# A change to a kernel

A Trainium2 kernel in raw Bass. Each change is traced through the code before it is run; then its result is given, and at the end why.

## The inputs

From the reference program:

~~~python
D_MODEL = 1024
BATCH = 1
SEQ = 512
DEPTH = 1
D_MIX = D_MODEL
C_CONV = D_MIX // 2
C_POOL = D_MIX - C_CONV
CONV_HEADS = 8
CONV_WIDTH = 31
POOL_WINDOWS = (2, 4, 8, 16)
N_POOL_GROUPS = len(POOL_WINDOWS)
POOL_GROUP = C_POOL // N_POOL_GROUPS
D_IN = 2 * C_CONV + C_POOL
D_FF = ((8 * D_MODEL // 3 + 255) // 256) * 256
RMS_EPS = 1e-6
LN_EPS = 1e-5
DEPTH_2 = 2
CHUNK = 64
Q_BLOCK = 128
N_A_LAYERS = DEPTH_2 // 2
N_B_LAYERS = DEPTH_2 - N_A_LAYERS
HEAD_DIM = 64
FOX_HEADS = D_MODEL // HEAD_DIM
DIFF_HEADS = D_MODEL // (2 * HEAD_DIM)
DIFF_V_DIM = 2 * HEAD_DIM
D_FF_2 = 2816
CONV_WIDTH_2 = 3
ROPE_THETA = 10000.0
RMS_EPS_2 = 1e-5
DN_ALPHA = (2 * DEPTH_2) ** 0.25
DN_BETA = (8 * DEPTH_2) ** -0.25
_drawn_inputs = setup_inputs
def setup_inputs(seed=0):
    out = dict(first_inputs(seed))
    for name, value in second_inputs(seed + 1).items():
        if name != "x":
            out[name + "_2"] = value
    return out
def setup_inputs(seed=0):
    import zlib
    import numpy as np
    out = dict(_drawn_inputs(seed))
    spreads = {}
    factors = {'b_in': 5.846, 'ln_b': 5.491, 'b_subln_g_2': 8.0, 'ffn_conv_b_2': 6.331}
    for name, (base, spread) in spreads.items():
        noise = np.random.default_rng([zlib.crc32(name.encode()), seed]).standard_normal(out[name].shape)
        drawn = base * np.exp(spread * noise) if base else spread * noise
        out[name] = __import__('jax').numpy.asarray(drawn.astype(out[name].dtype))
    for name, factor in factors.items():
        out[name] = (out[name] * factor).astype(out[name].dtype)
    return out
~~~

## The kernel

This version passes the check below. Parts that the changes do not touch are left out, as marked.

~~~python
from contextlib import ExitStack, contextmanager
import numpy as np
import concourse.bass as bass
from concourse import mybir
P = 128
S = 512
D = 1024
DT = D // P
QT = S // P
C_CONV = 512
CT = C_CONV // P
TAPS = 31
# ... lines 13 to 16 left out
HEAD = 64
FOX_HEADS = D // HEAD
CHUNK = 64
KEYS = S - P
# ... lines 21 to 24 left out
UNITS = DT
# ... lines 26 to 34 left out
AX_X = mybir.AxisListType.X
OPEN = 1
# ... lines 37 to 42 left out
STAGES = {}
# ... lines 44 to 48 left out
    STAGES[_name] = (_item, _turn)
# ... lines 50 to 85 left out
class Nth:
# ... lines 87 to 92 left out
    def times(self, m, k=0):
        return Nth(self.base * m + k, self.it, self.per * m)
    def n(self, k=0):
        return self.base + k if isinstance(self.it, int) else self.it * self.per + (self.base + k)
    def slot(self, size):
        assert self.per % size == 0
        return self.base % size
    def round(self, size, k=0):
        if isinstance(self.it, int):
            return self.base // size + k
        assert self.per % size == 0
        return self.it * (self.per // size) + (self.base // size + k)
class Chain:
    def __init__(self, eng, sem):
        self.eng, self.sem, self.count, self.it, self.per = eng, sem, 0, None, 0
    def did(self, ins):
        ins.then_inc(self.sem, 1)
        self.count += 1
    def sync(self, but=0):
        if self.it is None:
            self.eng.wait_ge(self.sem, self.count - but)
        else:
            self.eng.wait_ge(self.sem, self.it * self.per + self.count)
    def link(self, ins):
        self.did(ins)
        self.sync()
    @contextmanager
    def loop(self, times, per, first=0):
# ... lines 121 to 125 left out
        self.count, self.it = start + per * (times - first), None
def two_blocks(nc, A, out):
    ctx = ExitStack()
    with ctx:
        def sb(name, shape, dt=F32, stack=None):
            return (stack or ctx).enter_context(nc.sbuf_tensor(name, shape, dt))
        def pb(name, dt=F32):
            return ctx.enter_context(nc.psum_tensor(name, [P, 512], dt))
        def sem(name):
            return ctx.enter_context(nc.semaphore(name))
# ... lines 136 to 149 left out
        identr = sb("identr", [P, P], F32R)
        ident = identr.bitcast(F32)
        masks = sb("masks", [P, 2, P], F32R)
        work = sb("work", [P, 6, S])
        small = sb("small", [P, 108])
# ... lines 155 to 186 left out
        hid = sb("hid", [P, 2, S], stack=ffn)
        ffn.close()
        att = ExitStack()
        VH = sb("VH", [P, 2, S], F32R, stack=att)
        VL = sb("VL", [P, 2, S], F32R, stack=att)
        PTH = sb("PTH", [P, 2, QT * KEYS + S - P], F32R, stack=att)
        PTL = sb("PTL", [P, 2, QT * KEYS + S - P], F32R, stack=att)
        OH = sb("OH", [P, DT, S], F32R, stack=att)
        OL = sb("OL", [P, DT, S], F32R, stack=att)
        pmap = sb("pmap", [P, 4, S], stack=att)
        fox = ExitStack()
        wf, wf_h, wf_l = (x.rearrange("p (k h) -> p k h", h=FOX_HEADS)
                          for x in (pmap[:, 0, 0:DT * FOX_HEADS], PTH[:, 0, 0:DT * FOX_HEADS], PTL[:, 0, 0:DT * FOX_HEADS]))
        QX = sb("QX", [P, 2, 2, S], F32R, stack=fox)
        QB = sb("QB", [P, 2, 2, S], F32R, stack=fox)
        KX = sb("KX", [P, 2, S], F32R, stack=fox)
# ... lines 203 to 211 stand in the diff
        att.close()
        vt = work[:, 0, :]
        rot_sin = work[:, 1, :]
        qk = work[:, 2, :]
# ... lines 216 to 221 stand in the diff
        g_row, b_row = (last_rows[:, 2 * i:2 * i + 2, :].rearrange("p a s -> p (a s)") for i in range(2))
        shift_rows = [last_rows[:, 4 + i, :] for i in range(4)]
        x_last = work[:, 4, :]
        lam_row = [small[0:1, 40:42], small[0:1, 42:44], small[0:1, 44:45]]
        bank = [pb("bank0"), pb("bank1")]
        sc = [pb("score0"), pb("score1")]
# ... lines 228 to 230 left out
        wide_rstd, wide_mean = [sc[0], tb[0]], [sc[1], tb[1]]
        halves_of = [bank, ob]
        banks = bank + ob + sc
        y_bank = [sc[1], tb[1], tb[1], ob[0], ob[0], sc[1], sc[1], bank[0]]
# ... lines 235 to 245 left out
        bank_read = sems("bank_read", 2)
# ... lines 247 to 281 left out
        h_lo = sems("h_lo", 2)
        g_act = sem("g_act")
        ff_lin = sems("ff_lin", 2)
        gate_done = sem("gate_done")
        gate_a, gate_b = sem("gate_a"), sem("gate_b")
# ... lines 287 to 293 stand in the diff
        v_hi = sem("v_hi")
        qk_hi = sem("qk_hi")
        qk_lo = sem("qk_lo")
        s_done = sems("s_done", 2)
# ... lines 298 to 339 left out
        def rows_of_map(m):
            return [slice(HEAD * h + 32 * m, HEAD * h + 32 * m + 32) for h in range(2)]
# ... lines 342 to 345 left out
        def first_unit(u):
            return isinstance(u.it, int) and u.base == 0
# ... lines 348 to 353 left out
        def weave_units(Fori, part, apart=0):
            part(Nth(0), None)
            part(Nth(1), Nth(0))
            with Fori(0, (UNITS - 2) // 2 - apart) as it:
                for j in range(2):
                    part(Nth(2 + j, it, 2), Nth(1 + j, it, 2))
            for u in range(UNITS - 2 * apart, UNITS):
                part(Nth(u), Nth(u - 1))
            part(None, Nth(UNITS - 1))
        block = ctx.enter_context(nc.Block())
        @block.sync
        def _(sp):
# ... lines 366 to 387 left out
            for name, (r, n) in ROWS0.items():
                if name == "g_mix":
                    continue
                src = A[name]
                if len(src.shape) == 1:
                    src = src.rearrange("(t p) -> t p", p=P)
                else:
                    src = src.rearrange("l (t p) -> (l t) p", p=P)
# ... lines 396 to 437 left out
            def pack_k(u):
                turn = STAGES["qkv1"][1] + 4 * u + 1
                sp.wait_ge(bank_read[1], turn // 2 + 1)
                for e in range(2):
                    r = slice(HEAD * e, HEAD * e + HEAD)
                    sp.dma_start(KX[0:HEAD, e, :].bitcast(F32), part_l[1][r, :].bitcast(F32)).then_inc(k_packed[e], 16)
                    sp.dma_start(KX[HEAD:P, e, :].bitcast(F32), part_h[1][r, :].bitcast(F32)).then_inc(k_packed[e], 16)
                    sp.dma_start(KB[0:HEAD, e, :].bitcast(F32), part_h[1][r, :].bitcast(F32)).then_inc(k_packed[e], 16)
            def pack_bias(u):
                if u == 0:
                    sp.wait_ge(cc_ready, 2)
                else:
                    for c in range(2):
                        sp.wait_ge(s_done[c], 4 * u)
                for e in range(2):
                    for lo in range(2):
                        h = 32 * lo + 2 * u + e
                        sp.dma_start(KB[HEAD + lo:HEAD + lo + 1, e, :].bitcast(F32), CC[h:h + 1, :].bitcast(F32)).then_inc(k_packed[e], 16)
            def fox_load(u, j):
                g = Nth(STAGES["qkv1"][0] + 4 * u + j)
                c = j if j < 2 else 2
                src = a_in[:, :, c * D + u * P:c * D + (u + 1) * P]
# ... lines 460 to 463 left out
            def load_gates():
                sp.wait_ge(item_done, STAGES["qkv1"][0])
                sp.dma_start(wf[:, :, :], a_in[:, :, 3 * D:3 * D + FOX_HEADS]).then_inc(wf_in, 16)
                sp.dma_start(small[0:FOX_HEADS, 48:49], A["a_b_f_2"].rearrange("o h -> h o")).then_inc(wf_in, 16)
            for n in range(4 * UNITS + 8):
# ... lines 469 to 483 left out
                elif n >= 4 * UNITS:
                    c = n - 4 * UNITS
# ... lines 486 to 488 left out
            def halves_in(g, lower, upper):
                sp.wait_ge(w_lo, g.times(2).n(2 * (1 - RAW)))
                sp.dma_start(raw[:, g.slot(RAW), :, 0:HEAD], lower).then_inc(first_map[g.slot(RAW)], 16)
                sp.dma_start(raw[:, g.slot(RAW), :, HEAD:P], upper).then_inc(w_landed[g.slot(RAW)], 16)
            def diff_load(u, j):
                g = Nth(STAGES["qkv2"][0] + 4 * u + j)
                if j < 2:
                    w = (b_q, kv_w[:, :, 0:D])[j]
                    halves_in(g, w[:, :, u * HEAD:(u + 1) * HEAD], w[:, :, D // 2 + u * HEAD:D // 2 + (u + 1) * HEAD])
                else:
                    load(g, kv_w[:, 4 * (j - 2):4 * (j - 1), D + u * P:D + (u + 1) * P], 4)
# ... lines 500 to 514 stand in the diff
                for b in range(4):
                    r = 0 if b >= 2 else 32
                    sp.dma_start(rope[32 * b:32 * b + 32, 1, :], A["rope"][1][r:r + 32, :]).then_inc(rope_in, 16)
                sp.dma_start(lamr[:, :], A["b_lambda_2"].rearrange("o a d -> o (a d)")).then_inc(rope_in, 16)
            for n in range(4 * UNITS + 8):
# ... lines 520 to 522 left out
                if n < 4 * UNITS:
                    diff_load(*divmod(n, 4))
                else:
                    c = n - 4 * UNITS
                    g, w = Nth(STAGES["out2"][0] + c), b_out[:, :, c * P:(c + 1) * P]
                    load(g, w)
                if 0 <= u < UNITS and j == 0:
# ... lines 530 to 532 left out
            sp.wait_ge(item_done, STAGES["down2"][0])
            sp.dma_start(g_row, A["ln_ffn_g_2"][1:2, :].broadcast_to([P, D])).then_inc(rows_wide, 16)
            sp.dma_start(b_row, A["ln_ffn_b_2"][1:2, :].broadcast_to([P, D])).then_inc(rows_wide, 16)
            ov = out[0].rearrange("(q p) d -> p q d", p=P)
            for i, n in enumerate(Y_ORDER):
                q, half = divmod(n, 2)
                sp.wait_ge(y_done, i + 1)
                sp.dma_start(ov[:, q, half * S:(half + 1) * S], yout[:, n, :]).then_inc(y_out, 16)
            sp.wait_ge(y_out, 16 * 2 * QT)
        @block.gpsimd
        def _(pool):
            own = Chain(pool, gv)
            def low(g, kt=DT, turned=False, of=range(2), count=1):
                s = g.slot(SLOTS)
                for half in of:
# ... lines 548 to 552 left out
                    pool.wait_ge(w_hi, g.times(2).n(half + 1) if len(of) == 2 else count)
                    pool.tensor_tensor(wl, x, wh, ALU.subtract).then_inc(w_lo, 1)
# ... lines 555 to 566 left out
            pool.memset(masks[:, :, :].bitcast(F32), 0.0).then_inc(consts, 1)
# ... lines 568 to 571 left out
            pool.memset(masks[0:CHUNK, 1, CHUNK:P].bitcast(F32), MASKED).then_inc(consts, 1)
# ... lines 573 to 580 left out
            def lows_of_halves(m, follower):
                for h in range(2):
                    c = slice(h * HALF, (h + 1) * HALF)
                    for t, n in TILES_OF_HALF:
                        src = pairs_of[(DT * h + t) // 2 % 3][:, t % 2:t % 2 + n, :] if m == 1 else xres[:, t:t + n, c]
# ... lines 586 to 598 left out
            def pooled(i):
# ... lines 600 to 602 left out
                src, d, side = ppad[:, i, :], 1, 0
                while d < w:
                    dst = psums[:, side, :]
                    own.link(pool.tensor_tensor(dst[:, PAD:], src[:, PAD:], src[:, PAD - d:PAD + S - d], ALU.add))
                    src, d, side = dst, 2 * d, 1 - side
# ... lines 608 to 610 left out
            for n in range(12):
# ... lines 612 to 625 left out
                if n == 9:
                    pool.wait_ge(u_hi, 1)
                    pool.tensor_tensor(u_l[:, :], upad[:, PE_TILE, :], u_h[:, :].bitcast(F32), ALU.subtract).then_inc(u_lo, 1)
            def mixed_low(i):
                pool.wait_ge(pool_hi, i + 1)
                pool.tensor_tensor(XL[:, CT + i, :], mixp[:, i % 2, :], XH[:, CT + i, :].bitcast(F32),
                                   ALU.subtract).then_inc(pool_lo, 1)
# ... lines 633 to 638 left out
            for c in range(CT):
                pool.wait_ge(cv_hi, c + 1)
                pool.tensor_tensor(XL[:, c, :], vconv[:, c, :], XH[:, c, :].bitcast(F32),
                                   ALU.subtract).then_inc(cv_lo, 1)
# ... lines 643 to 652 left out
            def lows_of_hidden(name, layer):
                with pool.Fori(0, FT // 2) as it:
                    for j in range(2):
# ... lines 656 to 660 left out
                        pool.tensor_tensor(HL[:, bass.ds(it * 2 + j, 1), :], hid[:, j:j + 1, :],
                                           HH[:, bass.ds(it * 2 + j, 1), :].bitcast(F32), ALU.subtract).then_inc(h_lo[j], 1)
# ... lines 663 to 670 left out
            pool.tensor_tensor(wf_l[:, :, :], wf[:, :, :], wf_h[:, :, :].bitcast(F32), ALU.subtract).then_inc(wf_split, 1)
# ... lines 672 to 674 left out
            with pool.Fori(1, UNITS) as it:
# ... lines 676 to 679 left out
            lows_of_halves(3, "gu1")
            lows_of_hidden("gu1", 1)
            lows_of_down("down1")
            lows_of_halves(4, "qkv2")
            def sub_low(u):
# ... lines 685 to 709 stand in the diff
                    low(Nth(STAGES["out2"][0] + 2))
                else:
                    next_low(iu, 0)
                if not first_unit(au):
                    sub_low(au + -1)
                if iu is None:
# ... lines 716 to 726 stand in the diff
            for i in range(4, DT + 2):
                low(Nth(STAGES["out2"][0] + i))
            lows_of_halves(5, "gu2")
            lows_of_hidden("gu2", 2)
            lows_of_down("down2", True)
        @block.tensor
        def _(pe):
# ... lines 734 to 750 left out
            def bank_free(u):
                pe.wait_ge(bank_read[u.slot(2)], u.round(2))
# ... lines 753 to 1005 left out
            def mixer_ready(k):
                n = NORMS.index("conv")
                if k == CT + 2:
                    pe.wait_ge(rstd_ready, stat(n))
                    widen(sc[0], rstd, range(QT)).then_inc(rstd_wide, 1)
                    pe.wait_ge(shift_ready, centred_stat(n))
                    widen(sc[1], mean, range(QT)).then_inc(mean_wide, 1)
# ... lines 1013 to 1025 left out
            def unit_steps(name, u):
                turn0 = STAGES[name][1]
                item0 = STAGES[name][0]
                for tile in range(3):
                    for k in range(DT):
# ... lines 1031 to 1035 left out
                        step(u.times(4, item0 + part), tile % 2, XH, XL, k - kk, kk, UNIT[part],
                             part < 3, part != 2, tile < 2 and name == "qkv2")
# ... lines 1038 to 1045 left out
            def turn_v(name, u):
                pe.wait_ge(bank_read[0], u.times(4, STAGES[name][1] + 2).round(2, 1))
                bank_free(u.times(4, STAGES[name][1] + 3))
                for q in range(QT):
                    mm = pe.transpose(bank[1][:, q * P:(q + 1) * P], vt[:, q * P:(q + 1) * P], ident[:, :])
                mm.then_inc(v_turned, 1)
            def score(n, used, slot, i):
# ... lines 1053 to 1062 stand in the diff
                pe.wait_ge(ex[c], used.n() + OPEN)
                pe.matmul(sc[c][:, k], QX[:, slot, e, q], KX[:, e, k], start=True, stop=False)
                pe.matmul(sc[c][:, k], QB[0:HEAD + 2, slot, e, q], KB[0:HEAD + 2, e, k], start=False, stop=False)
                pe.matmul(sc[c][:, q], identr[:, :], masks[:, 0, :], start=False, stop=True).then_inc(s_done[c], 1)
            def turn_map(b, used, src, i):
                pe.wait_ge(pn[b], used.n(1))
                pe.wait_ge(pt_l[b], used.n() + OPEN)
                for j in range(i + 1):
                    mm = pe.transpose(tb[b][:, j * P:(j + 1) * P], src[:, j * P:(j + 1) * P], ident[:, :])
                mm.then_inc(t_done[b], 1)
            def attend(e, slot, turn):
                pe.wait_ge(o_read[e], turn.n() + OPEN)
                for j in range(QT):
                    mm = product(ob[e][:, j * P:], VH[:, slot, j * P:(j + 1) * P], VL[:, slot, j * P:(j + 1) * P],
                                 *(x[:, e, j * (KEYS + P):j * KEYS + S] for x in (PTH, PTL)), j == 0, j == QT - 1)
# ... lines 1078 to 1091 left out
            def out_steps(name, ready, pairs, scored):
                g, u = STAGES[name]
                for j, k in pairs:
# ... lines 1095 to 1097 left out
                    if k == 0 and j >= 2:
                        pe.wait_ge(ex[j - 2], scored + OPEN)
                    step(Nth(g + j), j if j < 2 else 2 + j, OH, OL, 0, k, DT, True, True)
                    yield
            def fox_slot(u):
                slot = u.slot(2)
                def work_of(sl):
# ... lines 1105 to 1115 left out
                    if sl >= 10:
                        e = sl - 10
                        pe.wait_ge(pt_l[e], u.times(4, 4).n() + OPEN)
                        pe.wait_ge(bank_read[1], u.times(4, STAGES["qkv1"][1] + 3).round(2, 1))
                        attend(e, slot, u)
                return work_of
            def fox_part(iu, au):
                if au is None:
                    unit_steps_fed("qkv1", 2)
                elif iu is None:
                    def ready(k):
                        for e in range(2):
                            pe.wait_ge(o_read[e], k + 1 + OPEN)
# ... lines 1129 to 1142 left out
            def diff_slot(u):
                slot = u.slot(2)
                first = 4 * UNITS
                def work_of(sl):
                    if sl == 1 and first_unit(u):
                        pe.wait_ge(lam_a, 1)
                        pe.matmul(tb[0][:, 0:1], ones[0:1, :], lam_row[2], start=True, stop=True).then_inc(lam_b, 1)
                    if sl == 3 and first_unit(u):
                        pe.wait_ge(lam_d, 1)
                    if sl == 1 and not first_unit(u):
                        turn_v("qkv2", u)
                    if sl == 2 and not (isinstance(u.it, int) and u.base == 0):
                        mean_square(u + -1)
# ... lines 1156 to 1162 stand in the diff
                        turn_map(i % 2, u.times(2, first + i // 2), pmap[:, 2 * (i % 2), :], i)
                    if sl == 11:
                        for b in range(2):
                            pe.wait_ge(pt_l[b], u.times(2, first + 2).n() + OPEN)
                        pe.wait_ge(bank_read[1], u.times(4, STAGES["qkv2"][1] + 3).round(2, 1))
                        attend(0, slot, u + UNITS)
# ... lines 1169 to 1174 left out
            def diff_part(iu, au):
                if au is None:
                    unit_steps_fed("qkv2", 4)
                elif iu is None:
                    def ready(k):
                        pe.wait_ge(sub_lo, k + 1 + OPEN)
# ... lines 1181 to 1185 left out
                    weave(unit_steps("qkv2", iu), diff_slot(au), FIRST_DIFF_STEPS, DT, lambda: turn_v("qkv2", au))
                else:
                    weave(unit_steps("qkv2", iu), diff_slot(au), DIFF_STEPS)
# ... lines 1189 to 1193 left out
        def _(act):
            own = Chain(act, av)
            def high(g, kt=DT, turned=False, of=range(2)):
                s = g.slot(SLOTS)
                act.wait_ge(w_landed[g.slot(RAW)], g.round(RAW, 1) * 16)
                if not (isinstance(g.it, int) and g.base < SLOTS):
                    act.wait_ge(item_done, g.n(1 - SLOTS))
                for half in of:
# ... lines 1202 to 1205 left out
                    act.activation(wh, x, ACT.Copy).then_inc(w_hi, 1)
# ... lines 1207 to 1212 left out
            def norm_in_halves(m, follower=None, gain=None):
# ... lines 1214 to 1224 left out
                def scaled(h, p, tiles=range(2)):
# ... lines 1226 to 1228 left out
                    for t in (2 * p + j for j in tiles):
                        at_t = t + (DT if m > 4 else 0)
                        act.wait_ge(x_centred, centred_tile(m, h, t) + 1)
                        act.activation(xres[:, t, c], xres[:, t, c], ACT.Identity, bias=pcol(f"ln_{gain}_b_2", at_t),
                                       scale=pcol(f"ln_{gain}_g_2", at_t)).then_inc(xn_ready, 1)
# ... lines 1234 to 1237 left out
                def tops(h, p, tiles=range(2)):
# ... lines 1239 to 1241 left out
                    for t, w in TILES_OF_HALF:
# ... lines 1243 to 1245 left out
                        src = pairs_of[(DT * h + t) // 2 % 3][:, t % 2:t % 2 + w, :] if m == 1 else xres[:, t:t + w, c]
# ... lines 1247 to 1319 left out
            for n, (kind, c) in enumerate(IN_ORDER):
# ... lines 1321 to 1335 left out
                if 3 <= n < 7:
                    act.wait_ge(taps_split, 2)
                    for j in range((n - 3) * DIAG_CHUNK, min((n - 2) * DIAG_CHUNK, TAPS)):
                        act.activation(dg_h[:, j, :], ident[:, :], ACT.Copy,
                                       scale=tap_h[:, j:j + 1].bitcast(F32)).then_inc(diag_h, 1)
# ... lines 1341 to 1416 left out
            def value_out(name, iu):
                act.wait_ge(item_done, iu.times(4, STAGES[name][0] + 4).n())
                src = ob[1 if name == "qkv1" else 0] if first_unit(iu) else bank[0]
                act.activation(vt[:, :], src[:, :], ACT.Copy).then_inc(bank_read[0], 1)
            def unit_high(name, iu, j):
                turned = j >= 2 and name == "qkv2" and not last_unit(iu)
                if turned:
                    act.wait_ge(first_map[j - 2], iu.times(16, 16).n(16))
                high(iu.times(4, STAGES[name][0] + j + 2), (UNIT[2:] + UNIT[:2])[j], turned)
            SLOT_OF_ITEM = (4, 8, 10, 12)
            def fox_part(iu, au):
                for sl in range(13):
                    if au is not None:
# ... lines 1430 to 1436 left out
                        if sl >= 11:
# ... lines 1438 to 1442 left out
                            act.activation(OH[r, at(au), :], ob[e][r, :].rearrange("p (a s) -> p a s", a=1), ACT.Copy).then_inc(o_hi, 1)
                    if iu is None and sl in SLOT_OF_ITEM[:2]:
                        high(Nth(STAGES["out1"][0] + 2 + SLOT_OF_ITEM.index(sl)))
                    if iu is not None and sl in SLOT_OF_ITEM:
                        j = SLOT_OF_ITEM.index(sl)
                        if j < 2:
                            act.wait_ge(item_done, iu.times(4, STAGES["qkv1"][0] + j + 1).n())
                            if au is not None:
                                for packed, count in ((q_packed, 6),) if j == 0 else ((k_packed[0], 5), (k_packed[1], 5)):
                                    act.wait_ge(packed, iu.times(16 * count).n())
                            act.activation(part_h[j], bank[j][:, :], ACT.Copy,
                                           scale=1.0 if j else HEAD ** -0.5).then_inc(qk_hi, 1)
# ... lines 1455 to 1467 left out
            def conv_hidden(name, layer):
                warm(ACT.Silu)
                def hidden(it, j):
                    g = Nth(STAGES[name][0] + 2 * j, it, 4)
                    for side, dst in ((0, act_g), (1, hid)):
                        act.wait_ge(item_done, g.n(1 + side))
                        if side == 0:
                            act.wait_ge(hid_ready[j], Nth(FT * (layer - 1) + j, it, 2).round(2) + OPEN)
                        else:
                            act.wait_ge(h_lo[j], Nth(FT * layer + j, it, 2).round(2) + OPEN)
                        n = it * 2 + (j + FT * side)
                        act.activation(dst[:, j, :], ff_banks(it, j)[side][:, :], ACT.Identity, bias=ff_par(layer - 1, 3, n),
                                       scale=ff_par(layer - 1, 2, n)).then_inc(ff_lin[side], 1)
                        high(g + side + 3)
                    act.wait_ge(bank_read[0], Nth(STAGES[name][1] + 2 * j, it, 4).round(2, 1))
                    act.activation(act_g[:, j, :], act_g[:, j, :], ACT.Silu).then_inc(g_act, 1)
                    act.wait_ge(hid_ready[j], Nth(FT * (layer - 1) + j, it, 2).round(2, 1) + OPEN)
                    act.activation(HH[:, bass.ds(it * 2 + j, 1), :], hid[:, j:j + 1, :], ACT.Copy).then_inc(h_hi, 1)
# ... lines 1486 to 1493 left out
            norm_in_halves(4, "qkv2", "ffn")
            def sub_root(u):
                act.wait_ge(sub_var, u.n(1))
                act.activation(osq[:, :], ob[1][:, :], ACT.Ln, bias=small[:, 46:47], scale=1.0 / P).then_inc(sub_ln, 1)
                act.wait_ge(sub_ln, u.n(1))
                act.activation(osq[:, :], osq[:, :], ACT.Exp, scale=-0.5).then_inc(sub_rs, 1)
            def sub_high(u):
# ... lines 1501 to 1508 stand in the diff
                if au is None:
# ... lines 1510 to 1520 stand in the diff
                    if sl == 2:
                        value_hi(1, au)
                        if before is not None:
                            sub_root(before)
# ... lines 1525 to 1529 left out
                    if sl == 4 and before is not None:
                        sub_high(before)
                    if iu is None and sl in HIGH_AT[:2]:
                        high(Nth(STAGES["out2"][0] + 2 + HIGH_AT.index(sl)))
                    if iu is not None:
# ... lines 1535 to 1538 left out
                    if sl == 12:
# ... lines 1540 to 1542 left out
                        act.wait_ge(o_done[0], au.n(UNITS + 1))
                        act.wait_ge(sub_lo, au.n() + OPEN)
                        act.activation(osb[:, :], ob[0][:, :], ACT.Copy).then_inc(o_read[0], 1)
                        act.wait_ge(o_read[0], au.n(UNITS + 1) + OPEN)
# ... lines 1547 to 1560 left out
            for h in range(2):
# ... lines 1562 to 1568 left out
                act.activation(x_last[:, c], xres[:, DT - 1, c], ACT.Copy, scale=pcol("ln_ffn_g_2", 2 * DT - 1)).then_inc(x_scaled, 1)
                root(n, h)
        @block.vector
        def _(dve):
            own = Chain(dve, dv)
            def add_squares(x, count):
                own.link(dve.tensor_tensor(tmp[0], x, x, ALU.mult))
                dve.tensor_tensor(ssq, ssq, tmp[0], ALU.add).then_inc(*count)
# ... lines 1577 to 1588 left out
            def moments(n, width, eps, h=None):
# ... lines 1590 to 1593 left out
                count = stat(n, h or 0)
# ... lines 1595 to 1665 left out
            def counted(per):
                return lambda first, times: own.loop(times, per)
# ... lines 1668 to 1710 left out
            def taps(c, a, b):
                for j in range(a, b):
# ... lines 1713 to 1715 left out
                    if j == 0:
                        ins = dve.tensor_scalar(part, upad[:, c, 0:S], tap(0, c), pcol("b_dw", c), ALU.mult, ALU.add)
                    elif j == 1:
                        ins = dve.tensor_scalar(part, upad[:, c, 1:1 + S], tap(1, c), None, ALU.mult)
                    else:
                        ins = dve.scalar_tensor_tensor(out=vconv[:, c, :] if j == TAPS - 2 else part, in0=upad[:, c, j:j + S],
# ... lines 1722 to 1801 left out
            def residual(name, items_of_tile, factor, gain, in_place=False):
# ... lines 1803 to 1817 left out
                if name in ("out1", "out2"):
# ... lines 1819 to 1824 left out
                    def add_up(t):
# ... lines 1826 to 1830 left out
                        to = (ssum, ssq) if t == DT - 3 else (sum_banks[0][:, :], sum_banks[1][:, :])
# ... lines 1832 to 1896 left out
            def fox_part(iu, au):
                for sl in range(13):
                    if au is not None:
# ... lines 1900 to 1913 left out
                        if sl >= 11:
# ... lines 1915 to 1917 left out
                            dve.tensor_tensor(OL[r, at(au), :], ob[e][r, :].rearrange("p (a s) -> p a s", a=1),
                                              OH[r, at(au), :].bitcast(F32), ALU.subtract).then_inc(o_read[e], 1)
                    if iu is not None and sl in (4, 8):
                        j = sl // 4 - 1
                        dve.wait_ge(qk_hi, iu.times(2, j).n(1))
                        dve.scalar_tensor_tensor(out=part_l[j], in0=bank[j][:, :], scalar=1.0 if j else HEAD ** -0.5,
                                                 in1=part_h[j].bitcast(F32), op0=ALU.mult,
                                                 op1=ALU.subtract).then_inc(bank_read[j], 1)
# ... lines 1926 to 1929 left out
            def conv_hidden(name, layer):
                def hidden(it, j):
                    h = Nth(FT * (layer - 1) + j, it, 2)
                    for side, dst in ((0, act_g), (1, hid)):
                        n = it * 2 + (j + FT * side)
                        src = ff_banks(it, j)[side]
# ... lines 1936 to 1939 left out
                        dve.scalar_tensor_tensor(
                            out=dst[:, j, 2:], in0=src[:, 0:S - 2], scalar=ff_par(layer - 1, 0, n),
                            in1=dst[:, j, 2:], op0=ALU.mult, op1=ALU.add).then_inc(bank_read[side], 1)
                    dve.wait_ge(bank_read[1], Nth(STAGES[name][1] + 2 * j + 1, it, 4).round(2, 1))
# ... lines 1944 to 1953 left out
            def make_lambda():
                for k in range(2):
                    own.link(dve.tensor_tensor(lamr[:, 2 * k * HEAD:(2 * k + 1) * HEAD], lamr[:, 2 * k * HEAD:(2 * k + 1) * HEAD],
                                               lamr[:, (2 * k + 1) * HEAD:(2 * k + 2) * HEAD], ALU.mult))
                    ins = dve.tensor_reduce(lam_row[0][:, k:k + 1], lamr[:, 2 * k * HEAD:(2 * k + 1) * HEAD], AX_X, ALU.add)
                    if k == 0:
                        own.link(ins)
                    else:
                        ins.then_inc(lam_c, 1)
                dve.wait_ge(lam_c, 2)
                own.link(dve.tensor_tensor(lam_row[2], lam_row[1][:, 0:1], lam_row[1][:, 1:2], ALU.subtract))
                dve.tensor_scalar(lam_row[2], lam_row[2], LAMBDA_INIT, None, ALU.add).then_inc(lam_a, 1)
                dve.wait_ge(lam_b, 1)
                dve.tensor_copy(small[:, 49:50], tb[0][:, 0:1]).then_inc(lam_d, 1)
                dve.wait_ge(lam_d, 1)
            def head_scaled(u):
                dve.wait_ge(sub_rs, u.n(1))
                dve.scalar_tensor_tensor(out=osb[:, :], in0=osb[:, :], scalar=small[:, 47:48], in1=osq[:, :],
# ... lines 1972 to 1991 stand in the diff
                    dve.wait_ge(ex[c], au.times(4, 4 * UNITS + i).n(1) + OPEN)
                    own.did(dve.reciprocal(small[:, 8 + m + c:9 + m + c], small[:, 4 + m + c:5 + m + c]))
                own.sync()
                own.link(dve.tensor_tensor(small[:, 9 + m:10 + m], small[:, 9 + m:10 + m], small[:, 49:50], ALU.mult))
                own.link(dve.tensor_scalar(pmap[:, m + 1, 0:k], pmap[:, m + 1, 0:k], small[:, 9 + m:10 + m], None, ALU.mult))
                dve.scalar_tensor_tensor(out=pmap[:, m, 0:k], in0=pmap[:, m, 0:k], scalar=small[:, 8 + m:9 + m],
                                         in1=pmap[:, m + 1, 0:k], op0=ALU.mult, op1=ALU.subtract).then_inc(pn[i % 2], 1)
            def diff_part(iu, au):
# ... lines 2000 to 2006 stand in the diff
                    if sl == 2:
                        value_lo(1, au)
                    if sl < 8:
                        row_max(sl, au.times(4, first + sl // 2))
                    if sl == 3 and not first_unit(au):
                        head_scaled(au + -1)
                    if iu is not None and sl in (5, 9):
                        rope_products(iu, (sl - 5) // 4)
                    if sl in (2, 4, 6, 8):
                        combine(au, sl // 2 - 1)
# ... lines 2017 to 2023 stand in the diff
            residual("out2", 1, ALPHA, "attn")
            conv_hidden("gu2", 2)
            residual("down2", len(DOWN), ALPHA, "ffn")
TAP_LOADS = 1 + 8
CONSTS = 3 + 2 * CT + 2 + PAD + 1 + 2
def rope_tables():
# ... lines 2030 to 2032 left out
    return np.stack([np.concatenate([cos, cos, cos, cos]), np.concatenate([-sin, sin, -sin, sin])])
# ... lines 2034 to 2049 left out
~~~

## The check

Each version is built for the chip and then run in the instruction-level simulator with its race detector on. The run must end, and the outputs must be finite and agree with the reference within bounds. A version can fail by a data race, a semaphore race, a deadlock, NaN or inf, wrong values, a read of memory that it has not written, or a refusal by the build. The simulator fills memory that was never written with NaN and refuses most reads of bytes that still belong to an earlier tile. The race detector takes semaphore waits and drains, with what follows from them, as order. Queue order serves between TensorE's matmuls and transposes, except in the row-tile case below; on another engine it does not order a compute instruction's write after an earlier compute instruction's read, whatever the distance. It also counts as data races, when nothing orders them, two engines on one PSUM bank and 32-partition quadrant, reads included; two matmuls from different row tiles of one tiling mode into one bank and quadrant; and two Pool instructions in which different Q7 cores both read or both write the same 16 partitions, the cores being counted from each operand's start partition. A wait on an engine's compute instruction covers its earlier compute instructions. Most reads of SBUF or PSUM bytes last written under another tensor's name are refused, padding included.

## Change 1, to the kernel above

~~~diff
--- before.py
+++ after.py
@@ -203,9 +203,10 @@
         KB = sb("KB", [P, 2, S], F32R, stack=fox)
         fox.close()
         dif = ExitStack()
-        QKH = sb("QKH", [P, 2, 2, S], F32R, stack=dif)
-        QKL = sb("QKL", [P, 2, 2, S], F32R, stack=dif)
-        QHZ, QLZ = (x[:, 1, 0:2 * S].rearrange("p (c s) -> p c s", c=2) for x in (PTH, PTL))
+        QD = sb("QD", [P, 2, 2, S], F32R, stack=dif)
+        QZ = sb("QZ", [P, 2, 2, S], F32R, stack=dif)
+        KD = PTH[:, 1, 0:2 * S].rearrange("p (c s) -> p c s", c=2)
+        QL = PTL[:, 1, 0:S]
         rope = sb("rope", [P, 2, S], stack=dif)
         lamr = sb("lamr", [1, 4 * HEAD], stack=dif)
         dif.close()
@@ -216,6 +217,7 @@
         osb = work[:, 3, :]
         osq = work[:, 4, :]
         CC = work[:, 5, :].bitcast(F32R)
+        rot_k = work[:, 5, :]
         gate_z, gate_e, gate_one = (pmap[0:FOX_HEADS, i, :] for i in (1, 2, 3))
         part_h = [work[:, 1 + j, :].bitcast(F32R) for j in range(2)]
         part_l = [work[:, 3 + j, :].bitcast(F32R) for j in range(2)]
@@ -287,7 +289,8 @@
         bias_ones = sem("bias_ones")
         q_packed, k_packed = sem("q_packed"), sems("k_packed", 2)
         hid_ready = sems("hid_ready", 2)
-        roped = sem("roped")
+        roped, bank_roped = sem("roped"), sem("bank_roped")
+        q_top, k_top, k_low = sem("q_top"), sem("k_top"), sem("k_low")
         zeros_ready, q_padded = sem("zeros_ready"), sem("q_padded")
         cc_ready = sem("cc_ready")
         v_turned = sem("v_turned")
@@ -500,15 +503,17 @@
             def pad_q(u):
                 if u == 0:
                     sp.wait_ge(zeros_ready, 2)
-                else:
-                    for c in range(2):
-                        sp.wait_ge(s_done[c], 4 * (UNITS + u))
-                slot, lo_count = u % 2, 2 * u + 1
-                for z, x, ready, count in ((QHZ, QKH, qk_hi, 2 * UNITS + lo_count), (QLZ, QKL, qk_lo, lo_count + OPEN)):
-                    sp.wait_ge(ready, count)
-                    for c in range(2):
-                        for r in rows_of_map(c):
-                            sp.dma_start(z[r, c, :].bitcast(F32), x[r, slot, 0, :].bitcast(F32)).then_inc(q_padded, 16)
+                slot = u % 2
+                own_rows, other_rows = [rows_of_map(c) for c in range(2)], [rows_of_map(1 - c) for c in range(2)]
+                sp.wait_ge(q_top, 2 * u + 2)
+                for r, o in zip(own_rows[1], other_rows[1]):
+                    sp.dma_start(QD[o, slot, 1, :].bitcast(F32), QD[r, slot, 1, :].bitcast(F32)).then_inc(q_padded, 16)
+                sp.wait_ge(qk_lo, u + 1 + OPEN)
+                for r, o in zip(own_rows[0], other_rows[0]):
+                    sp.dma_start(QD[o, slot, 0, :].bitcast(F32), QD[r, slot, 0, :].bitcast(F32)).then_inc(q_padded, 16)
+                for c in range(2):
+                    for r in own_rows[c]:
+                        sp.dma_start(QZ[r, slot, c, :].bitcast(F32), QL[r, :].bitcast(F32)).then_inc(q_padded, 16)
             def load_rope():
                 sp.wait_ge(item_done, STAGES["qkv2"][0])
                 sp.dma_start(rope[:, 0, :], A["rope"][0]).then_inc(rope_in, 16)
@@ -685,25 +690,21 @@
                 pool.wait_ge(sub_hi, u.n(1))
                 pool.tensor_tensor(OL[:, at(u), :], osb[:, :].rearrange("p (a s) -> p a s", a=1),
                                    OH[:, at(u), :].bitcast(F32), ALU.subtract).then_inc(sub_lo, 1)
-            for x in (QHZ, QLZ):
-                pool.memset(x.bitcast(F32), 0.0).then_inc(zeros_ready, 1)
-            def rope_sum(iu, j):
-                pool.wait_ge(bank_read[j], iu.times(4, STAGES["qkv2"][1] + j).round(2, 1))
+            def rope_sum(iu):
+                pool.wait_ge(bank_read[0], iu.times(4, STAGES["qkv2"][1]).round(2, 1))
                 pool.tensor_tensor(qk[:, :], qk[:, :], rot_sin[:, :], ALU.add).then_inc(roped, 1)
-            def rope_low(iu, j):
-                pool.wait_ge(qk_hi, iu.times(2, 2 * UNITS + j).n(1))
-                pool.tensor_tensor(QKL[:, iu.slot(2), j, :], qk[:, :], QKH[:, iu.slot(2), j, :].bitcast(F32),
-                                   ALU.subtract).then_inc(qk_lo, 1)
+            def rope_low(iu):
+                pool.wait_ge(q_top, iu.times(2).n(1))
+                pool.wait_ge(q_padded, iu.times(128).n())
+                pool.tensor_tensor(QL[:, :], qk[:, :], QD[:, iu.slot(2), 0, :].bitcast(F32), ALU.subtract).then_inc(qk_lo, 1)
             def next_low(iu, j):
                 low(iu.times(4, STAGES["qkv2"][0] + j + 2), (UNIT[2:] + UNIT[:2])[j], j >= 2 and not last_unit(iu))
             def unit_lows(iu, au):
                 if au is None:
                     next_low(iu, 1)
-                    rope_sum(iu, 0)
                     next_low(iu, 2)
-                    rope_low(iu, 0)
-                    rope_sum(iu, 1)
-                    rope_low(iu, 1)
+                    for slot in range(2):
+                        pool.memset(QZ[:, slot].bitcast(F32), 0.0).then_inc(zeros_ready, 1)
                     next_low(iu, 3)
                     return
                 if iu is None:
@@ -716,11 +717,9 @@
                     low(Nth(STAGES["out2"][0] + 3))
                 else:
                     next_low(iu, 1)
-                    rope_sum(iu, 0)
-                    rope_low(iu, 0)
+                    rope_sum(iu)
+                    rope_low(iu)
                     next_low(iu, 2)
-                    rope_sum(iu, 1)
-                    rope_low(iu, 1)
                     next_low(iu, 3)
             weave_units(pool.Fori, unit_lows, 1)
             sub_low(Nth(UNITS - 1))
@@ -1053,10 +1052,10 @@
                 c = n % 2
                 q, k = slice(i * P, (i + 1) * P), slice(0, (i + 1) * P)
                 pe.wait_ge(ex[c], used.n() + OPEN)
-                pe.matmul(sc[c][:, k], QLZ[:, c, q], QKH[:, slot, 1, k], start=True, stop=False)
-                pe.matmul(sc[c][:, k], QHZ[:, c, q], QKH[:, slot, 1, k], start=False, stop=False)
-                pe.matmul(sc[c][:, k], QHZ[:, c, q], QKL[:, slot, 1, k], start=False, stop=False)
-                pe.matmul(sc[c][:, q], identr[:, :], masks[:, 1, :], start=False, stop=True).then_inc(s_done[c], 1)
+                pe.matmul(sc[c][:, k], QD[:, slot, c, q], KD[:, c, k], start=True, stop=False)
+                pe.matmul(sc[c][0:CHUNK, i * P + CHUNK:(i + 1) * P], identr[0:CHUNK, 0:CHUNK], masks[0:CHUNK, 1, CHUNK:P],
+                          start=False, stop=False)
+                pe.matmul(sc[c][:, k], QZ[:, slot, c, q], KD[:, c, k], start=False, stop=True).then_inc(s_done[c], 1)
             def score_packed(n, used, slot, i):
                 c, e = n % 2, n % 2
                 q, k = slice(i * P, (i + 1) * P), slice(0, (i + 1) * P)
@@ -1156,7 +1155,9 @@
                     if sl < 8:
                         if sl == 0:
                             pe.wait_ge(q_padded, u.times(128).n(128))
-                            pe.wait_ge(qk_lo, u.times(2, 2).n() + OPEN)
+                            pe.wait_ge(k_low, u.n(1))
+                        if sl == 1:
+                            pe.wait_ge(bank_read[1], u.times(4, STAGES["qkv2"][1] + 1).round(2, 1))
                         score(sl, u.times(4, first + sl // 2), slot, sl // 2)
                     if sl in (4, 6, 8, 10):
                         i = sl // 2 - 2
@@ -1501,8 +1502,16 @@
                 act.wait_ge(sub_n, u.n(1))
                 act.activation(OH[:, at(u), :], osb[:, :].rearrange("p (a s) -> p a s", a=1), ACT.Copy).then_inc(sub_hi, 1)
             def rope_hi(iu, j):
-                act.wait_ge(roped, iu.times(2, j + 1).n())
-                act.activation(QKH[:, iu.slot(2), j, :], qk[:, :], ACT.Copy).then_inc(qk_hi, 1)
+                if j == 0 and first_unit(iu):
+                    act.wait_ge(bank_roped, 1)
+                elif j == 0:
+                    act.wait_ge(roped, iu.n())
+                else:
+                    act.wait_ge(bank_roped, iu.n(2))
+                src = bank[j] if j or first_unit(iu) else qk
+                for c in range(2):
+                    to = KD[:, c, :] if j else QD[:, iu.slot(2), c, :]
+                    act.activation(to, src[:, :], ACT.Copy).then_inc(k_top if j else q_top, 1)
             HIGH_AT = (3, 5, 8)
             def diff_part(iu, au):
                 first = 4 * UNITS
@@ -1510,11 +1519,11 @@
                     unit_high("qkv2", iu, 1)
                     unit_high("qkv2", iu, 2)
                     rope_hi(iu, 0)
+                    rope_hi(iu, 1)
+                    unit_high("qkv2", iu, 3)
+                    value_out("qkv2", iu)
                     act.wait_ge(lam_c, 1)
                     act.activation(lam_row[1], lam_row[0], ACT.Exp).then_inc(lam_c, 1)
-                    value_out("qkv2", iu)
-                    rope_hi(iu, 1)
-                    unit_high("qkv2", iu, 3)
                     return
                 before = None if first_unit(au) else au + -1
                 for sl in range(13):
@@ -1972,20 +1981,44 @@
                                          op0=ALU.mult, op1=ALU.mult).then_inc(sub_n, 1)
             def rope_products(iu, j):
                 scale = 1.0 if j else HEAD ** -0.5
+                in_bank = j == 1 or first_unit(iu)
                 dve.wait_ge(item_done, iu.times(4, STAGES["qkv2"][0] + j + 1).n())
-                dve.wait_ge(qk_lo, iu.times(2, j).n() + OPEN)
-                own.did(dve.scalar_tensor_tensor(out=qk[:, :], in0=bank[j][:, :], scalar=scale, in1=rope[:, 0, :],
-                                                 op0=ALU.mult, op1=ALU.mult))
+                if not in_bank:
+                    dve.wait_ge(qk_lo, iu.n() + OPEN)
+                    own.did(dve.scalar_tensor_tensor(out=qk[:, :], in0=bank[j][:, :], scalar=scale, in1=rope[:, 0, :],
+                                                     op0=ALU.mult, op1=ALU.mult))
+                rot = rot_k if in_bank else rot_sin
                 for h in range(2):
                     of, to = slice(HEAD * h, HEAD * h + HEAD), slice(HEAD - HEAD * h, P - HEAD * h)
-                    if h:
+                    if h and not in_bank:
                         own.sync()
-                    ins = dve.scalar_tensor_tensor(out=rot_sin[to, :], in0=bank[j][of, :], scalar=scale, in1=rope[of, 1, :],
+                    ins = dve.scalar_tensor_tensor(out=rot[to, :], in0=bank[j][of, :], scalar=scale, in1=rope[of, 1, :],
                                                    op0=ALU.mult, op1=ALU.mult)
-                    if h:
+                    if h and not in_bank:
                         ins.then_inc(bank_read[j], 1)
                     else:
                         own.did(ins)
+                if in_bank:
+                    own.sync()
+                    own.link(dve.scalar_tensor_tensor(out=bank[j][:, :], in0=bank[j][:, :], scalar=scale, in1=rope[:, 0, :],
+                                                      op0=ALU.mult, op1=ALU.mult))
+                    dve.tensor_tensor(bank[j][:, :], bank[j][:, :], rot[:, :], ALU.add).then_inc(bank_roped, 1)
+            def first_q_low(iu):
+                dve.wait_ge(q_top, 1)
+                dve.tensor_tensor(QL[:, :], bank[0][:, :], QD[:, 0, 0, :].bitcast(F32), ALU.subtract).then_inc(qk_lo, 1)
+                dve.wait_ge(q_top, 2)
+                dve.wait_ge(qk_lo, 1 + OPEN)
+                dve.memset(small[:, 89:90], 0.0).then_inc(bank_read[0], 1)
+            def k_lows(iu):
+                for c in range(2):
+                    dve.wait_ge(k_top, iu.times(2, c + 1).n())
+                    for i, (r, o) in enumerate(zip(rows_of_map(c), rows_of_map(1 - c))):
+                        ins = dve.tensor_tensor(KD[o, c, :], bank[1][r, :], KD[r, c, :].bitcast(F32), ALU.subtract)
+                        if i == 0:
+                            own.did(ins)
+                        else:
+                            own.sync()
+                            ins.then_inc(bank_read[1] if c else k_low, 1)
             def combine(au, i):
                 k, m = (i + 1) * P, 2 * (i % 2)
                 for c in range(2):
@@ -2000,7 +2033,9 @@
                 first = 4 * UNITS
                 if au is None:
                     rope_products(iu, 0)
+                    first_q_low(iu)
                     rope_products(iu, 1)
+                    k_lows(iu)
                     make_lambda()
                     return
                 for sl in range(11):
@@ -2017,7 +2052,9 @@
                     if sl in (4, 7, 8, 10):
                         i = (4, 7, 8, 10).index(sl)
                         map_lo(i % 2, au.times(2, first + i // 2), 0, i)
-            weave_units(counted(40), diff_part)
+                if iu is not None:
+                    k_lows(iu)
+            weave_units(counted(46), diff_part)
             head_scaled(Nth(UNITS - 1))
             dve.wait_ge(sub_n, UNITS)
             dve.wait_ge(sub_lo, UNITS + OPEN)
~~~

### Trace

**1. Diff hunk by hunk.**
- Buffers: QKH, QKL, QHZ and QLZ go. QD and QZ `[P,2,2,S]` replace them; KD is a view of PTH[:,1,0:1024], QL of PTL[:,1,0:512].
- `rot_k` names work[:,5,:], the bytes of CC.
- New semaphores: `bank_roped`, `q_top`, `k_top`, `k_low`.
- `pad_q` (SP): eight DMAs per unit into QD and QZ; the `s_done` waits go.
- Pool: `rope_sum` and `rope_low` serve q alone; QZ is memset in unit 0.
- PE: `score` has three matmuls, the mask one cut to 64×64; slot waits change to `k_low` and `bank_read[1]`.
- ACT: `rope_hi` makes two copies per operand, from bank[0] or bank[1] or qk; unit 0 is reordered.
- DVE: rotation in the bank, `first_q_low`, `k_lows`, loop count 40 → 46.

**2. Space and names.** QD and QZ have the shapes of QKH and QKL, so there is no growth. PTH has 4·384+384 = 1920 columns per half, so 1024 fit. Diff attention calls `attend(0, ...)` and `map_lo(..., 0, i)`, which use half 0 only. KD and QL are views of PTH and PTL, so the tensor names stay consistent within them.

**3. Score algebra.** `rows_of_map(0)` is 0:32 and 64:96; map 1 is 32:64 and 96:128. QD[:, slot, c] holds q high in its own rows and, after the DMAs, that q high again in the other rows. KD[:, c] holds k high in own rows and k low in the other rows. QZ holds q low in own rows and zero elsewhere. The sum is qh·kh + qh·kl + ql·kh, the same three terms as before. The mask block `masks[0:CHUNK, 1, CHUNK:P]` is the only nonzero part shown by the memset to MASKED, and its output is partitions 0:64, columns i·128+64 onward. The first matmul with `start=True` covers columns k, so the later ones accumulate there. The values hold.

**4. Counts.** `q_padded`: 2+2+4 = 8 DMAs, 128 per unit, which matches `u.times(128).n(128)`. `bank_roped`: unit 0 gives 2, each later unit 1, so unit u ends at u+2, matching `iu.n(2)`. `roped`: first increment in unit 1, so `iu.n()` = u is right. Chain: steady q links 2; k links h=0, h=1 and the in-place product, 3; `k_lows` 2. That is 7 against 4 before, plus 3 per unit and 6 per two-unit trip: 46 is right.

**5. Is KD overwritten while unit u−1 still scores from it?** ACT writes KD after `act.wait_ge(bank_roped, iu.n(2))`. DVE reaches `rope_products(iu, 1)` at slot 9, past `row_max` for slots 0 to 7. Lines inside `row_max` are left out, so its wait on the scores cannot be quoted; it must consume each score, and `combine` at slot 8 also waits `ex[c]` for its last pair, which follows those scores. No fault is shown here.

**6. Does unit 0 read bank[0] from two engines at once?** After `rope_products(iu, 0)`, bank[0] holds rotated q and `bank_roped` is 1. ACT passes `act.wait_ge(bank_roped, 1)` and, with `src = bank[0]`, issues:
- c=0: `act.activation(QD[:, 0, 0, :], bank[0])`, q_top → 1;
- c=1: `act.activation(QD[:, 0, 1, :], bank[0])`, q_top → 2.

There is no wait between the two. DVE runs `first_q_low`:
`dve.wait_ge(q_top, 1)` and then `dve.tensor_tensor(QL[:, :], bank[0][:, :], QD[:, 0, 0, :]...)`.
The value 1 proves only the first copy complete. The second ACT copy may be reading all four quadrants of bank[0] while DVE reads the same four. The closing `dve.wait_ge(q_top, 2)` stands after the tensor_tensor and guards only the release of the bank. ACT does not wait for `qk_lo` before c=1 either. The Trainium skill's PSUM page states that two engines on one bank and quadrant collide, a ScalarE read with a VectorE read included. The check counts the same as a data race. This pair is unordered.

**7. Does the k side repeat it?** `rope_hi(iu, 1)` makes two copies from bank[1], each raising `k_top`. `k_lows` with c=0 waits `iu.times(2, 1).n()`: 1 in unit 0, 7 in unit 3, 15 in unit 7. These mean the first copy of that unit only. DVE then reads `bank[1][r, :]` for r = 0:32 and 64:96, while ACT's c=1 copy reads bank[1] over all 128 partitions. Quadrants 0 and 2 are shared, and the pair has no order in any unit. For c=1 the wait is 2u+2, which is sound. The KD bytes themselves are ordered: c=0 rows are written by DVE after `k_top` 2u+1, and ACT's second copy writes KD[:, 1]. The fault is the bank alone.

**8. Can another edge order those pairs?** For step 6 an order would need DVE's read to follow q_top 2, or ACT's c=1 copy to follow `qk_lo` of unit 0. Neither appears between the quoted lines. The preceding DVE work precedes `bank_roped`, so it cannot follow the copies.

**9. Other places.** `rope_low` in later units waits `q_top` 2u+1 and reads qk in SBUF while ACT reads qk for c=1: two reads of SBUF, no PSUM. The DMA into QD[o, slot, 0] waits `qk_lo`, after the Pool read of that slice. QZ's memsets raise `zeros_ready` to 2 before the first DMA. Operands: `k_lows` has one PSUM and one SBUF input in the same quadrant, with a shifted output; the in-place bank write is fp32. Unit 0 has no visible cycle: DVE's `q_top` wait is met by ACT after `bank_roped`, and the k rotation follows.

**10. Weighing.** Values, counts and operands appear sound. The unordered ACT and DVE reads of bank[0] in unit 0 come first, followed by bank[1] in every unit. The lack of order holds on every schedule, so a detector working from waits should report it. The forecast is a data race, a PSUM bank conflict.

Verdict before the run: it fails with a data race (chance of passing: 6 in 100).

### Result

The version failed with a data race.

~~~text
PsumBankConflict: PSUM bank conflict (core 0): DVE READ(bank0) and the earlier Activation READ(bank0) both use PSUM bank 0, partitions 0-31, and nothing orders them: the earlier instruction is Activation instruction #935 and engine DVE is only synchronized with Activation instructions through #934.
Prior Instruction I-9175 : ACT Activation out=[dt.float32r@QD_set+512:[[2048, 128], [1, 512]]] in=[dt.float32@bank0_set:[[512, 128], [1, 512]], 0, 1, 0] func=ActivationFunctionType.Copy  update:S[q_top]++1
Current Instruction I-11390 : DVE TensorTensor wait:S[q_top]>=1 out=[dt.float32r@PTL_set+1920:[[3840, 128], [1, 512]]] in=[dt.float32@bank0_set:[[512, 128], [1, 512]], dt.float32@QD_set:[[2048, 128], [1, 512]]] op=AluOpType.subtract  update:S[qk_lo]++1
~~~

## Trying a fix

Step 6 found this: Activation #935 is the second copy from `bank[0]`, raising `q_top` to 2, while the DVE TensorTensor waits only for 1 and so covers #934. Step 7's `k_top` wait has the same slip on `bank[1]`. Both need the second copy's count before DVE reads.

~~~diff
--- before.py
+++ after.py
@@ -2005,12 +2005,11 @@
                     dve.tensor_tensor(bank[j][:, :], bank[j][:, :], rot[:, :], ALU.add).then_inc(bank_roped, 1)
             def first_q_low(iu):
-                dve.wait_ge(q_top, 1)
+                dve.wait_ge(q_top, 2)
                 dve.tensor_tensor(QL[:, :], bank[0][:, :], QD[:, 0, 0, :].bitcast(F32), ALU.subtract).then_inc(qk_lo, 1)
-                dve.wait_ge(q_top, 2)
                 dve.wait_ge(qk_lo, 1 + OPEN)
                 dve.memset(small[:, 89:90], 0.0).then_inc(bank_read[0], 1)
             def k_lows(iu):
                 for c in range(2):
-                    dve.wait_ge(k_top, iu.times(2, c + 1).n())
+                    dve.wait_ge(k_top, iu.times(2, 2).n())
                     for i, (r, o) in enumerate(zip(rows_of_map(c), rows_of_map(1 - c))):
                         ins = dve.tensor_tensor(KD[o, c, :], bank[1][r, :], KD[r, c, :].bitcast(F32), ALU.subtract)
~~~

DVE now reads `bank[0]` after `q_top` 2 and `bank[1]` after `k_top` 2u+2, so both ACT copies of each operand are complete. ACT waits for nothing from DVE between its two copies, so no cycle arises. No increment or chain count changes. The remaining risk is a second fault hidden by this early stop, likely around the new buffers or the left-out slot lines. Chance of passing: 77 in 100.

The patched version passed the check.

The run confirms that, with both waits at the second copy's count, no bank conflict or other fault shows; it was not run on a chip. The patch cures the fault. The overlap that it removes, of the DVE subtract with ACT's second copy, is the fault itself. The `k_top` edit was not tested alone. Another place to mend is `rope_hi`, where ACT could hold the c=1 copy until DVE's read is done; that was not run.

## Why change 1 failed

The rule, from the check and the Trainium skill's PSUM page, is that two engines may not use one bank and 32-partition quadrant at once, reads included.

Before the change `rope_hi` read `qk`, which lies in SBUF, and the low part was formed by subtracting the high part from `qk` as well, so ACT and its partner shared no bank here.

A chip can be harmed: that page measures concurrent ScalarE and VectorE reads raising `PSUM_COLLISION`, mostly with wrong data. The second copy is queued right behind the first, so overlap is likely (not run).

The trace in hindsight. Step 6 decided it, and step 8 closed the search for another edge, as the message confirms. Step 7's bank[1] pair, with `k_top` waits of 1, 7 and 15 in units 0, 3 and 7, recounts correctly, but no run shows it: the failing run stopped at bank[0], and the patched version mends both. Step 5 rested on left-out `row_max` lines, as it said. The patched version passed with the KD writes in place, so the check found no race there, though the lines that give the order stay unseen.

To carry over. When a value is left in a PSUM bank for two engines to use, check that each access by one engine, reads included, is ordered before or after every access by the other to that bank and quadrant. A wait for the copy whose output is needed may leave a later copy unordered.
